# A change to a kernel

A Trainium2 kernel in Tile for eight cores. Each change is traced through the code before it is run; then its result is given, and at the end why.

## The inputs

From the reference program:

~~~python
D_MODEL = 1024
BATCH = 1
SEQ = 256
DEPTH = 2
D_FF = 2816
D_MIX = D_MODEL
POOL_CH = D_MIX // 2
POOL_WINDOWS = (2, 4, 8, 16)
POOL_GROUPS = len(POOL_WINDOWS)
POOL_GC = POOL_CH // POOL_GROUPS
CONV_CH = D_MIX - POOL_CH
CONV_WIDTH = 31
AB_IN = POOL_CH + 2 * CONV_CH
SGU_CH = D_MIX
SGU_HEADS = 8
SGU_HC = SGU_CH // SGU_HEADS
CHUNK = 128
N_EVEN = (DEPTH + 1) // 2
N_ODD = DEPTH // 2
EPS = 1e-6
kernel_name = "hybrid_pool_conv_sgu_macaron"
_drawn_inputs = setup_float32
def setup_float32(seed: int = 0) -> dict:
    key = jax.random.key(0)
    ks = iter(jax.random.split(key, 32))
    def nrm(shape, scale):
        return jax.random.normal(next(ks), shape, jnp.float32) * scale
    def gain(shape):
        return 1.0 + nrm(shape, 0.05)
    return {
        "x": nrm((BATCH, SEQ, D_MODEL), 1.0),
        "ffn1_norm": gain((DEPTH, D_MODEL)),
        "ffn1_w_in": nrm((DEPTH, D_MODEL, 2 * D_FF), D_MODEL ** -0.5),
        "ffn1_w_out": nrm((DEPTH, D_FF, D_MODEL), D_FF ** -0.5),
        "mix_norm": gain((DEPTH, D_MODEL)),
        "ffn2_norm": gain((DEPTH, D_MODEL)),
        "ffn2_w_in": nrm((DEPTH, D_MODEL, 2 * D_FF), D_MODEL ** -0.5),
        "ffn2_w_out": nrm((DEPTH, D_FF, D_MODEL), D_FF ** -0.5),
        "ab_w_in": nrm((N_EVEN, D_MODEL, AB_IN), D_MODEL ** -0.5),
        "pool_w": nrm((N_EVEN, POOL_GROUPS, POOL_GC, POOL_GC), POOL_GC ** -0.5),
        "pool_b": nrm((N_EVEN, POOL_GROUPS, POOL_GC), 0.02),
        "pool_scale": 0.5 + nrm((N_EVEN, POOL_CH), 0.05),
        "conv_w": nrm((N_EVEN, CONV_WIDTH, CONV_CH), CONV_WIDTH ** -0.5),
        "conv_b": nrm((N_EVEN, CONV_CH), 0.02),
        "conv_ln_g": gain((N_EVEN, CONV_CH)),
        "conv_ln_b": nrm((N_EVEN, CONV_CH), 0.02),
        "ab_w_out": nrm((N_EVEN, D_MIX, D_MODEL), D_MIX ** -0.5),
        "sgu_w_in": nrm((N_ODD, D_MODEL, 2 * SGU_CH), D_MODEL ** -0.5),
        "sgu_ln_g": gain((N_ODD, SGU_CH)),
        "sgu_ln_b": nrm((N_ODD, SGU_CH), 0.02),
        "sgu_w": nrm((N_ODD, SGU_HEADS, CHUNK, CHUNK), CHUNK ** -0.5),
        "sgu_b": 1.0 + nrm((N_ODD, SGU_HEADS, CHUNK), 0.05),
        "sgu_w_out": nrm((N_ODD, SGU_CH, D_MODEL), SGU_CH ** -0.5),
        "final_norm": gain((D_MODEL,)),
    }
def setup_float32(seed=0):
    import zlib
    import numpy as np
    out = dict(_drawn_inputs(seed))
    spreads = {}
    factors = {'pool_b': 7.805,
     'conv_b': 3.172,
     'conv_ln_b': 6.462,
     'sgu_ln_g': 3.727,
     'sgu_ln_b': 8.0,
     'sgu_b': 3.485}
    for name, (base, spread) in spreads.items():
        noise = np.random.default_rng([zlib.crc32(name.encode()), seed]).standard_normal(out[name].shape)
        drawn = base * np.exp(spread * noise) if base else spread * noise
        out[name] = __import__('jax').numpy.asarray(drawn.astype(out[name].dtype))
    for name, factor in factors.items():
        out[name] = (out[name] * factor).astype(out[name].dtype)
    return out
def setup_inputs():
    return {k: jnp.asarray(v).astype(jnp.bfloat16) for k, v in setup_float32(0).items()}
~~~

## The kernel

This version passes the check below. Lines that stand in the diff are not repeated here, as marked.

~~~python
import ml_dtypes
import numpy as np
import concourse.bass as bass
from concourse import mybir
EIGHT = ("core_a", "core_b", "hbm")
BF = mybir.dt.bfloat16
F32 = mybir.dt.float32
AF = mybir.ActivationFunctionType
OP = mybir.AluOpType
D, FF, FS = 1024, 2816, 352
MT = [128, 128, 96]
EPS = 1e-6
WINDOWS = (2, 4, 8, 16)
def input_shard_spec():
    return {
        "ffn1_w_out": (None, EIGHT, None),
        "ffn2_w_out": (None, EIGHT, None),
        "sgu_w": (None, EIGHT, None, None),
        "sgu_w_out": (None, EIGHT, None),
        "sgu_ln_g": (None, EIGHT),
        "sgu_ln_b": (None, EIGHT),
        "sgu_b": (None, EIGHT, None),
        "conv_w": (None, None, EIGHT),
        "conv_b": (None, EIGHT),
        "conv_ln_g": (None, EIGHT),
        "conv_ln_b": (None, EIGHT),
        "pool_w": (None, ("core_a", "core_b"), "hbm", None),
        "pool_b": (None, ("core_a", "core_b"), None),
        "pool_scale": (None, ("core_a", "core_b")),
    }
def band_matrices():
    t = np.arange(128)
    out = np.zeros((4, 128, 3, 128), np.float32)
    for g, w in enumerate(WINDOWS):
        for tt in range(128):
            lo = max(0, tt - w + 1)
            out[g, lo : tt + 1, 0, tt] = 1.0 / min(tt + 1, w)
            out[g, lo : tt + 1, 1, tt] = 1.0 / w
            for s in range(tt - w + 1, 0):
                out[g, 128 + s, 2, tt] = 1.0 / w
        out[g, t, 0, t] -= 1.0
        out[g, t, 1, t] -= 1.0
    return out.reshape(4 * 128, 384)
def kernel(tc, ins, outs):
    nc = tc.nc
    E = mybir.EngineType
    out = outs[0]
    groups = [list(range(8))]
    npbf = ml_dtypes.bfloat16
    sel_np = np.tile(np.eye(16, dtype=np.float32), (8, 1))
# ... lines 51 to 67 stand in the diff
                for n in range(2):
# ... lines 69 to 88 stand in the diff
        wab = P.tile([128, 8, 320], BF, name="wab")
        wabo_p = P.tile([128, D], BF, name="wabo_p")
        wabo_c = P.tile([64, D], BF, name="wabo_c")
        poolw = P.tile([64, 128], BF, name="poolw")
        wsg = P.tile([128, 8, 2, 128], BF, name="wsg")
        wsgo = P.tile([128, D], BF, name="wsgo")
        sgw = P.tile([128, 128], BF, name="sgw")
# ... lines 96 to 109 stand in the diff
            src = ffn_src(l)[0][k * 128:(k + 1) * 128, :].rearrange("p (g f) -> p g f", g=2)
            return dma(win[l][:, k, :, :], src[:, :, bass.ds(pid * FS, FS)])
        def load_wout(l, j):
            m = MT[j]
            return dma(wout[l][:m, j, :], ffn_src(l)[1][j * 128:j * 128 + m, :])
# ... lines 115 to 151 stand in the diff
                src = ins["sgu_w_in"][0].rearrange("(k p) (g f) -> p k g f", p=128, g=2)
                for k in range(8):
                    th.append(lambda k=k: dma(wsg[:, k, :, :], src[:, k, :, bass.ds(pid * 128, 128)]))
                th.append(lambda: dma(wsgo[:], ins["sgu_w_out"][0]))
                th.append(lambda: dma(sgw[:], ins["sgu_w"][0, 0]))
                th.append(lambda: dma(sgb_row[:], ins["sgu_b"][0]))
                th.append(lambda: dma(sgbb[:], ins["sgu_ln_b"][0, :].partition_broadcast(128)))
            else:
                for k in range(8):
                    th.append(lambda k=k: load_win(l, k))
                for j in range(3):
# ... lines 163 to 186 stand in the diff
        with tc.manual_schedule(engines={E.PE, E.DVE, E.Activation, E.Pool, E.SP}), \
                tc.collective(replica_groups=groups, shared_outs=shared, sems=n_cc) as cc:
            sem_i = [0]
            def next_sem():
                sem_i[0] += 1
                return cc.sems[sem_i[0] - 1]
            def a2a(dst, src):
                s = next_sem()
                inc = cc.remote_dma_broadcast_einops(
                    dst[:], src[:], remote_sem=s, rearrange="R (S p) f -> S (R p) f")
                cc.wait_inc(s, inc, acquire=[dst[:]])
            def allgather(dst, src, pat):
# ... lines 199 to 374 stand in the diff
                pt = psum("st", [128, 128], BF)
                nc.tensor.transpose(pt[:], msk[:], ident)
                nc.vector.tensor_copy(wT[:], pt[:])
                p2_ = psum("sel", [128, 128])
                nc.tensor.matmul(p2_[:], sgbb[:], wT[:], start=True, stop=False)
                nc.tensor.matmul(p2_[:], ones_row[:], sgb_row[:], start=False, stop=True)
                nc.vector.tensor_copy(tsg[:], p2_[:])
# ... lines 382 to 433 stand in the diff
                    return ab_slots(h)
# ... lines 435 to 471 stand in the diff
            final(1)
~~~

## The check

Each version is built for the chip and then run in the instruction-level simulator with its race detector on. The run must end, and the outputs must be finite and agree with the reference within bounds. A version can fail by a data race, a semaphore race, a deadlock, NaN or inf, wrong values, a read of memory that it has not written, or a refusal by the build. The simulator fills memory that was never written with NaN and refuses most reads of bytes that still belong to an earlier tile. Tile gives a tile its slot at its first write; tiles of one tag take their slots in the order in which the code first writes them, while other ready work may be reordered; a deadlock over slots is found when the kernel is built.

## Change 1, to the kernel above

~~~diff
--- before.py
+++ after.py
@@ -51,17 +51,14 @@
     st2_np = np.tile(np.eye(64, dtype=np.float32), (2, 1)) * 0.5
     eye_np = np.eye(128, dtype=np.float32)
     const_d = nc.inline_tensor(
-        np.concatenate([eye_np, sel_np, st2_np], axis=1).astype(npbf), name="k_consts")
+        np.concatenate([eye_np, sel_np, 0.5 * sel_np, st2_np], axis=1).astype(npbf), name="k_consts")
     band_d = nc.inline_tensor(band_matrices().astype(npbf), name="k_bands")
-    pid = nc.sync.partition_id()
+    eyef_d = nc.inline_tensor(eye_np, name="k_eyef")
     with tc.sbuf_pool(name="sb", bufs=1) as P, tc.sbuf_pool(name="wk", bufs=2) as W, \
             tc.psum_pool(name="ps", bufs=1) as PP:
-        def psum(tag, shape, dt=F32, bufs=1):
-            return PP.tile(shape, dt, tag=tag, name="ps_" + tag, bufs=bufs)
-        n_cc = 48
-        recv_a2a = {}
-        recv_ag = {}
-        recv_st = {}
+        def psum(tag, shape, dt=F32):
+            return PP.tile(shape, dt, tag=tag, name="ps_" + tag, bufs=2 if tag in "gu" else 1)
+        recv_a2a, recv_ag, recv_st, recv_rt, recv_rr = {}, {}, {}, {}, {}
         shared = []
         for h in range(2):
             for l in range(6):
@@ -69,20 +66,26 @@
                     recv_a2a[h, l, n] = P.tile([128, 512], BF, name=f"ra{h}{l}{n}")
                     shared.append(recv_a2a[h, l, n][:])
                 recv_ag[h, l] = P.tile([128, 128, 8], BF, name=f"rg{h}{l}")
-                shared.append(recv_ag[h, l][:])
+                recv_rt[h, l] = P.tile([128, 1], F32, name=f"rt{h}{l}")
+                shared += [recv_ag[h, l][:], recv_rt[h, l][:]]
+                if l < 5:
+                    recv_rr[h, l] = P.tile([128, 8, 16], F32, name=f"rr{h}{l}")
+                    shared.append(recv_rr[h, l][:])
             for m in range(2):
                 recv_st[h, m] = P.tile([128, 8, 6], F32, name=f"rs{h}{m}")
                 shared.append(recv_st[h, m][:])
+        n_cc = 68
         xt = [P.tile([128, D], BF, name=f"xt{h}") for h in range(2)]
         xown = P.tile([32, D], BF, name="xown")
-        consts = P.tile([128, 208], BF, name="consts")
+        consts = P.tile([128, 224], BF, name="consts")
         ident = consts[:, 0:128]
-        sel = consts[:, 128:144]
-        st2 = consts[:, 144:208]
-        prm = P.tile([80, 128], BF, name="prm")
+        sel = {1.0: consts[:, 128:144], 0.5: consts[:, 144:160]}
+        st2 = consts[:, 160:224]
+        eyef = P.tile([128, 128], F32, name="eyef")
+        prm0 = P.tile([56, 128], BF, name="prm0")
+        prm1 = P.tile([32, 128], BF, name="prm1")
         band = P.tile([128, 3, 128], BF, name="band")
-        win = {}
-        wout = {}
+        win, wout = {}, {}
         for l in (0, 2, 3, 5):
             win[l] = P.tile([128, 8, 2, FS], BF, name=f"win{l}")
             wout[l] = P.tile([128, 3, D], BF, name=f"wout{l}")
@@ -96,14 +99,24 @@
         sgb_row = P.tile([1, 128], BF, name="sgb_row")
         sgbb = P.tile([128, 128], BF, name="sgbb")
         convb_row = P.tile([1, 64], BF, name="convb_row")
-        ones = P.tile([128, 128], BF, name="ones")
+        ones_col = P.tile([128, 1], BF, name="ones_col")
         ones_row = P.tile([1, 128], BF, name="ones_row")
-        mhalf = P.tile([128, 16], F32, name="mhalf")
+        ones_f = P.tile([128, 128], F32, name="ones_f")
+        warm = P.tile([128, 512], BF, name="warm")
+        mhalf = P.tile([128, 1], F32, name="mhalf")
+        gvec = P.tile([128, 56], F32, name="gvec")
+        gv1 = P.tile([128, 32], F32, name="gv1")
+        pbh = P.tile([128, 1], F32, name="pbh")
+        gbuf = P.tile([128, 288], BF, name="gbuf")
+        cdiag = P.tile([128, 16, 64], BF, name="cdiag")
+        wT = P.tile([128, 128], BF, name="wT")
+        tsg = P.tile([128, 128], F32, name="tsg")
+        junk = P.tile([128, 1], F32, name="junk")
         SP = nc.sync
+        ACT = nc.scalar
         def ffn_src(l):
             i, nm = {0: (0, "ffn1"), 2: (0, "ffn2"), 3: (1, "ffn1"), 5: (1, "ffn2")}[l]
             return ins[nm + "_w_in"][i], ins[nm + "_w_out"][i]
-        pending = []
         def dma(o, i):
             return SP.dma_start(out=o, in_=i)
         def load_win(l, k):
@@ -115,37 +128,6 @@
         def load_wab(lo, hi, sec):
             src = ins["ab_w_in"][0].rearrange("(k p) f -> p k f", p=128)
             return dma(wab[:, :, lo:hi], src[:, :, bass.ds(pid * 64 + sec, 64)])
-        dma(xt[0][:], ins["x"][0, 0:128, :])
-        dma(consts[:], const_d[:, :])
-        dma(xt[1][:], ins["x"][0, 128:256, :])
-        nc.vector.memset(prm[:], 0.0)
-        for r, nm in ((0, "ffn1_norm"), (16, "mix_norm"), (32, "ffn2_norm")):
-            dma(prm[r:r + 16, :], ins[nm][:, :].rearrange("l (k p) -> (l k) p", p=128))
-        dma(prm[48:56, :], ins["final_norm"][:].rearrange("(k p) -> k p", p=128))
-        for k in range(8):
-            load_win(0, k)
-        for h in range(2):
-            dma(xown[h * 16:(h + 1) * 16, :], ins["x"][0, bass.ds(pid * 16 + h * 128, 16), :])
-        for j in range(3):
-            load_wout(0, j)
-        dma(prm[56:57, :], ins["pool_b"][0])
-        dma(prm[57:58, :], ins["pool_scale"][:, :])
-        dma(prm[58:59, 0:64], ins["conv_ln_g"][:, :])
-        dma(prm[59:60, 0:64], ins["conv_ln_b"][:, :])
-        dma(prm[60:61, :], ins["sgu_ln_g"][:, :])
-        dma(prm[61:62, :], ins["sgu_ln_b"][:, :])
-        dma(prm[64:79, :], ins["conv_w"][0, 0:30, :].rearrange("(j s) c -> j (s c)", s=2))
-        dma(prm[79:80, 0:64], ins["conv_w"][0, 30:31, :])
-        load_wab(0, 64, 512)
-        load_wab(64, 128, 512)
-        load_wab(128, 192, 1024)
-        load_wab(192, 256, 1024)
-        load_wab(256, 320, 0)
-        dma(band[:], band_d[bass.ds((pid // 2) * 128, 128), :].rearrange("p (m t) -> p m t", m=3))
-        dma(poolw[:], ins["pool_w"][0, 0])
-        dma(wabo_p[:], ins["ab_w_out"][0, bass.ds((pid // 2) * 128, 128), :])
-        dma(wabo_c[:], ins["ab_w_out"][0, bass.ds(pid * 64 + 512, 64), :])
-        dma(convb_row[:], ins["conv_b"][:, :])
         def loads_for(l):
             th = []
             if l == 4:
@@ -163,24 +145,14 @@
                     th.append(lambda j=j: load_wout(l, j))
             return th
         queue = loads_for(2) + loads_for(3) + loads_for(4) + loads_for(5)
-        def pump(ins_after, n):
+        def pump(after, n=1):
             for _ in range(n):
                 if queue:
                     d = queue.pop(0)()
                     tc.add_manual_dep(
-                        d.ins, ins_after.ins.name,
+                        d.ins, after.ins.name,
                         mybir.DependencyInfo(mybir.DependencyClass.Sync, mybir.DependencyReason.DATA),
                         reason="pace")
-        nc.vector.memset(ones[:], 1.0 / 1024.0)
-        nc.vector.memset(ones_row[:], 1.0)
-        nc.vector.memset(mhalf[:], -0.5)
-        gvec = P.tile([128, 80], F32, name="gvec")
-        gbuf = P.tile([128, 288], BF, name="gbuf")
-        nc.vector.memset(gbuf[:], 0.0)
-        cdiag = P.tile([128, 16, 64], BF, name="cdiag")
-        wT = P.tile([128, 128], BF, name="wT")
-        tsg = P.tile([128, 128], F32, name="tsg")
-        xres = {}
         def G(l):
             o = {0: 0, 1: 16, 2: 32, 3: 8, 4: 24, 5: 40, 6: 48}[l]
             return gvec[:, o:o + 8]
@@ -199,176 +171,304 @@
                 s = next_sem()
                 inc = cc.remote_dma_broadcast_einops(dst[:], src[:], remote_sem=s, repeat=pat)
                 cc.wait_inc(s, inc, acquire=[dst[:]])
-            def rsqrt(src, n, tagn):
-                r = W.tile([128, n], F32, name="rs" + tagn, tag="rs" + tagn)
-                nc.gpsimd.tensor_tensor(r[:], src, mhalf[:, 0:n], OP.pow)
+            def rsqrt(src, m, tagn):
+                r = W.tile([m, 1], F32, name="rs" + tagn, tag="rs" + tagn, bufs=4)
+                nc.gpsimd.tensor_tensor(r[:], src, mhalf[:m, :], OP.pow)
                 return r
-            xn = {}
-            def prm_setup():
-                pt = psum("sel", [128, 80], BF)
-                nc.tensor.transpose(pt[:], prm[:, :], ident[0:80, 0:80])
+            xn, xres, rrow, rtok = {}, {}, {}, {}
+            dma(xt[0][:], ins["x"][0, 0:128, :])
+            pid = SP.partition_id()
+            nc.vector.memset(warm[:], 0.0)
+            nc.vector.memset(mhalf[:], -0.5)
+            nc.vector.memset(ones_col[:], 1.0 / 1024.0)
+            nc.vector.memset(ones_row[:], 1.0)
+            nc.vector.memset(ones_f[:], 1.0)
+            nc.vector.memset(prm1[:], 0.0)
+            nc.vector.memset(gbuf[:], 0.0)
+            nc.vector.memset(junk[:], 0.0)
+            ACT.dma_start(out=consts[:], in_=const_d[:, :])
+            for r, nm in ((0, "ffn1_norm"), (16, "mix_norm"), (32, "ffn2_norm")):
+                ACT.dma_start(out=prm0[r:r + 16, :], in_=ins[nm][:, :].rearrange("l (k p) -> (l k) p", p=128))
+            ACT.dma_start(out=prm0[48:56, :], in_=ins["final_norm"][:].rearrange("(k p) -> k p", p=128))
+            ACT.activation(junk[:], mhalf[:], AF.Silu)
+            for k in range(4):
+                load_win(0, k)
+            dma(xt[1][:], ins["x"][0, 128:256, :])
+            for k in range(4, 8):
+                load_win(0, k)
+            dma(eyef[:], eyef_d[:, :])
+            for h in range(2):
+                dma(xown[h * 16:(h + 1) * 16, :], ins["x"][0, bass.ds(pid * 16 + h * 128, 16), :])
+            for j in range(3):
+                load_wout(0, j)
+            load_wab(0, 64, 512)
+            load_wab(64, 128, 512)
+            load_wab(128, 192, 1024)
+            load_wab(192, 256, 1024)
+            load_wab(256, 320, 0)
+            dma(prm1[0:1, :], ins["pool_b"][0])
+            dma(prm1[1:2, :], ins["pool_scale"][:, :])
+            dma(prm1[2:3, 0:64], ins["conv_ln_g"][:, :])
+            dma(prm1[3:4, 0:64], ins["conv_ln_b"][:, :])
+            dma(prm1[4:5, :], ins["sgu_ln_g"][:, :])
+            dma(prm1[16:31, :], ins["conv_w"][0, 0:30, :].rearrange("(j s) c -> j (s c)", s=2))
+            dma(prm1[31:32, 0:64], ins["conv_w"][0, 30:31, :])
+            dma(convb_row[:], ins["conv_b"][:, :])
+            dma(band[:], band_d[bass.ds((pid // 2) * 128, 128), :].rearrange("p (m t) -> p m t", m=3))
+            dma(poolw[:], ins["pool_w"][0, 0])
+            dma(wabo_p[:], ins["ab_w_out"][0, bass.ds((pid // 2) * 128, 128), :])
+            dma(wabo_c[:], ins["ab_w_out"][0, bass.ds(pid * 64 + 512, 64), :])
+            pw = psum("o0", [128, 512])
+            for _ in range(5):
+                nc.tensor.matmul(pw[:], warm[:, 0:128], warm[:], start=True, stop=True)
+            def prm_setup0():
+                pt = psum("g", [128, 56], BF)
+                nc.tensor.transpose(pt[:], prm0[:, :], ident[0:56, 0:56])
                 nc.vector.tensor_copy(gvec[:], pt[:])
+            def prm_setup1():
+                pt = psum("sel", [128, 32], BF)
+                nc.tensor.transpose(pt[:], prm1[:, :], ident[0:32, 0:32])
+                nc.vector.tensor_copy(gv1[:], pt[:])
+                nc.vector.tensor_scalar(pbh[:], gv1[:, 0:1], 0.5, None, OP.mult)
+                nc.vector.tensor_tensor(
+                    cdiag[:], st2.unsqueeze(1).to_broadcast([128, 16, 64]),
+                    gv1[:, 16:32].unsqueeze(2).to_broadcast([128, 16, 64]), OP.mult)
             def start(h):
+                xn[h, 0] = P.tile([128, 128, 8], BF, name=f"xn0{h}")
+                ss = W.tile([128, 1], F32, name="ss")
                 sq = W.tile([128, D], BF, name="sqs")
-                ss = W.tile([128, 1], F32, name="ss")
-                nc.scalar.activation(sq[:], xt[h][:], AF.Square, accum_out=ss[:])
+                ACT.activation(sq[:], xt[h][:], AF.Square, accum_out=ss[:])
+                pts = []
+                for n, tag in ((0, "sel"), (1, "st")):
+                    pt = psum(tag, [128, 4, 128], BF)
+                    pts.append(pt)
+                    for b in range(4):
+                        nc.tensor.transpose(pt[:, b, :], xt[h][:, (4 * n + b) * 128:(4 * n + b + 1) * 128], ident)
+                nc.vector.tensor_tensor(
+                    xn[h, 0][:, :, 0:4].rearrange("p t k -> p k t"), pts[0][:],
+                    G(0)[:, 0:4].unsqueeze(2).to_broadcast([128, 4, 128]), OP.mult)
+                for b in range(2):
+                    ACT.activation(xn[h, 0][:, :, 4 + b], pts[1][:, b, :], AF.Copy, scale=G(0)[:, 4 + b:5 + b])
+                nc.vector.tensor_tensor(
+                    xn[h, 0][:, :, 6:8].rearrange("p t k -> p k t"), pts[1][:, 2:4, :],
+                    G(0)[:, 6:8].unsqueeze(2).to_broadcast([128, 2, 128]), OP.mult)
                 ms = W.tile([128, 1], F32, name="ms1")
                 nc.vector.tensor_scalar(ms[:], ss[:], 1.0 / D, EPS, OP.mult, OP.add)
-                r = rsqrt(ms[:], 1, "1")
-                xs = W.tile([128, D], BF, name="xs")
-                nc.vector.tensor_scalar(xs[:], xt[h][:], r[:], None, OP.mult)
-                xn[h, 0] = P.tile([128, 128, 8], BF, name=f"xn0{h}")
-                for n in range(2):
-                    pt = psum(f"o{n}", [128, 4, 128], BF)
-                    for b in range(4):
-                        nc.tensor.transpose(pt[:, b, :], xs[:, (4 * n + b) * 128:(4 * n + b + 1) * 128], ident)
-                    if n == 0:
-                        nc.vector.tensor_tensor(
-                            xn[h, 0][:, :, 0:4].rearrange("p t k -> p k t"), pt[:],
-                            G(0)[:, 0:4].unsqueeze(2).to_broadcast([128, 4, 128]), OP.mult)
-                    else:
-                        for b in range(4):
-                            nc.scalar.activation(xn[h, 0][:, :, 4 + b], pt[:, b, :], AF.Copy,
-                                                 scale=G(0)[:, 4 + b:5 + b])
+                rtok[h, 0] = rsqrt(ms[:], 128, "1")
+            def start_row(h):
+                dg = W.tile([128, 128], F32, name="dg0")
+                nc.vector.tensor_scalar(dg[:], eyef[:], rtok[h, 0][:], None, OP.mult)
+                pr = psum("sel", [128, 128])
+                nc.tensor.matmul(pr[:], ones_f[:], dg[:], start=True, stop=True)
+                rrow[h, 0] = P.tile([128, 128], F32, name=f"rr0{h}")
+                nc.vector.tensor_copy(rrow[h, 0][:], pr[:])
             def start_own():
-                pt = psum("sel", [128, 8, 32], BF)
+                pt = psum("st", [128, 8, 32], BF)
                 for b in range(8):
                     nc.tensor.transpose(pt[:, b, :], xown[:, b * 128:(b + 1) * 128], ident[0:32, 0:32])
                 for h in range(2):
                     xres[h] = P.tile([128, 8, 16], F32, name=f"xr{h}i")
                     nc.vector.tensor_copy(xres[h][:], pt[:, :, h * 16:(h + 1) * 16])
-            def out_mm(h, l, parts, scale):
-                last = None
-                for n in range(2):
+            def out_slots(h, l, parts, scaled):
+                def one(n):
+                    ps_ = parts()
                     po = psum(f"o{n}", [128, 512])
-                    for j, (lhs, rhs) in enumerate(parts):
-                        last = nc.tensor.matmul(po[:], lhs, rhs[:, n * 512:(n + 1) * 512],
-                                                start=j == 0, stop=j == len(parts) - 1)
+                    for j, (lhs, rhs) in enumerate(ps_):
+                        mm = nc.tensor.matmul(po[:], lhs, rhs[:, n * 512:(n + 1) * 512],
+                                              start=j == 0, stop=j == len(ps_) - 1)
                     sb = W.tile([128, 512], BF, name=f"part{h}{n}")
+                    sc = rtok[h, l][:] if scaled else 1.0
                     if n == 0:
-                        nc.scalar.activation(sb[:], po[:], AF.Copy, scale=scale)
+                        ACT.activation(sb[:], po[:], AF.Copy, scale=sc)
                     else:
-                        nc.vector.tensor_scalar(sb[:, 0:256], po[:, 0:256], scale, None, OP.mult)
-                        nc.scalar.activation(sb[:, 256:512], po[:, 256:512], AF.Copy, scale=scale)
+                        nc.vector.tensor_scalar(sb[:, 0:256], po[:, 0:256], sc, None, OP.mult)
+                        ACT.activation(sb[:, 256:512], po[:, 256:512], AF.Copy, scale=sc)
                     a2a(recv_a2a[h, l, n], sb)
-                pump(last, 5)
-            def p1(h, l):
-                pss = psum("sel", [128, 8, 16])
-                for b in range(8):
-                    nc.tensor.matmul(pss[:, b, :], recv_a2a[h, l, b // 4][:, (b % 4) * 128:(b % 4 + 1) * 128],
-                                     sel, start=True, stop=True)
-                xnew = P.tile([128, 8, 16], F32, name=f"xr{h}{l}")
-                nc.vector.tensor_tensor(xnew[:], xres[h][:], pss[:], OP.add)
-                xres[h] = xnew
-                sq = W.tile([128, 8, 16], BF, name="sq")
-                nc.scalar.activation(sq[:], xnew[:], AF.Square)
-                xg = W.tile([128, 8, 16], F32, name="xg")
-                nc.vector.tensor_tensor(xg[:], xnew[:], G(l + 1).unsqueeze(2).to_broadcast([128, 8, 16]), OP.mult)
-                return sq, xg
-            def p2(h, l, sq, xg):
-                pst = psum("st", [128, 16])
-                for b in range(8):
-                    nc.tensor.matmul(pst[:], ones[:], sq[:, b, :], start=b == 0, stop=b == 7)
-                ms = W.tile([128, 16], F32, name="ms")
-                nc.vector.tensor_scalar(ms[:], pst[:], EPS, None, OP.add)
-                r = rsqrt(ms[:], 16, "16")
-                xs = P.tile([128, 16, 8], BF, name=f"xsend{h}{l}")
-                nc.vector.tensor_tensor(xs[:].rearrange("p t k -> p k t"), xg[:],
-                                        r[:].unsqueeze(1).to_broadcast([128, 8, 16]), OP.mult)
-                dst = recv_ag[h, l]
-                allgather(dst, xs, "R p t k -> S p (R t) k")
-                xn[h, l + 1] = dst
-            def ffn_chunk(h, l, j, ht):
+                    pump(mm)
+                return [lambda: one(0), lambda: one(1)]
+            def back(h, l):
+                st = {}
+                sl = sel[1.0 if l in (1, 4) else 0.5]
+                def p1():
+                    pss = psum("sel", [128, 8, 16])
+                    for b in range(8):
+                        nc.tensor.matmul(pss[:, b, :], recv_a2a[h, l, b // 4][:, (b % 4) * 128:(b % 4 + 1) * 128],
+                                         sl, start=True, stop=True)
+                    xnew = P.tile([128, 8, 16], F32, name=f"xr{h}{l}")
+                    nc.vector.tensor_tensor(xnew[:], xres[h][:], pss[:], OP.add)
+                    xres[h] = xnew
+                    xs = P.tile([128, 16, 8], BF, name=f"xsend{h}{l}")
+                    nc.vector.tensor_tensor(xs[:].rearrange("p t k -> p k t"), xnew[:],
+                                            G(l + 1).unsqueeze(2).to_broadcast([128, 8, 16]), OP.mult)
+                    allgather(recv_ag[h, l], xs, "R p t k -> S p (R t) k")
+                    xn[h, l + 1] = recv_ag[h, l]
+                    sq = W.tile([128, 8, 16], BF, name="sq")
+                    ACT.activation(sq[:], xnew[:], AF.Square)
+                    st["sq"] = sq
+                def p2():
+                    pst = psum("st", [16, 1])
+                    for b in range(8):
+                        nc.tensor.matmul(pst[:], st["sq"][:, b, :], ones_col[:], start=b == 0, stop=b == 7)
+                    ms = W.tile([16, 1], F32, name="ms")
+                    nc.vector.tensor_scalar(ms[:], pst[:], EPS, None, OP.add)
+                    r = rsqrt(ms[:], 16, "16")
+                    allgather(recv_rt[h, l], r, "R p o -> S (R p) o")
+                    rtok[h, l + 1] = recv_rt[h, l]
+                    if l < 5:
+                        dg = W.tile([16, 16], F32, name="dg")
+                        nc.vector.tensor_scalar(dg[:], eyef[0:16, 0:16], r[:], None, OP.mult)
+                        st["dg"] = dg
+                def p3():
+                    if l == 5:
+                        return
+                    pr = psum("st", [128, 16])
+                    nc.tensor.matmul(pr[:], ones_f[0:16, :], st["dg"][:], start=True, stop=True)
+                    rs = P.tile([128, 16], F32, name=f"rsend{h}{l}")
+                    nc.vector.tensor_copy(rs[:], pr[:])
+                    allgather(recv_rr[h, l], rs, "R p t -> S p R t")
+                    rrow[h, l + 1] = recv_rr[h, l]
+                return [p1, p2, p3]
+            def row(h, l):
+                t = rrow[h, l]
+                return t[:] if l == 0 else t[:].rearrange("p r t -> p (r t)")
+            def glu_post1(h, l, j, pg):
                 m = MT[j]
-                x = xn[h, l]
-                pg = psum("g", [128, 128], bufs=2)
-                pu = psum("u", [128, 128], bufs=2)
-                for gi, pt in ((0, pg), (1, pu)):
-                    for k in range(8):
-                        nc.tensor.matmul(pt[:m, :], win[l][:, k, gi, j * 128:j * 128 + m], x[:, :, k],
-                                         start=k == 0, stop=k == 7)
-                s = W.tile([128, 128], BF, name="silu")
-                nc.scalar.activation(s[:m, :], pg[:m, :], AF.Silu)
+                t1 = W.tile([128, 128], F32, name="t1")
+                nc.vector.tensor_tensor(t1[:m, :], pg[:m, :], row(h, l)[:m], OP.mult)
+                s = W.tile([128, 128], BF, name="silu", bufs=3)
+                ACT.activation(s[:m, :], t1[:m, :], AF.Silu)
+                return s
+            def glu_post2(ht, j, s, pu):
+                m = MT[j]
                 nc.vector.tensor_tensor(ht[:m, j, :], s[:m, :], pu[:m, :], OP.mult)
             def ffn_slots(h, l):
                 ht = W.tile([128, 3, 128], BF, name=f"ht{h}")
-                return [lambda j=j: ffn_chunk(h, l, j, ht) for j in range(3)] + [
-                    lambda: out_mm(h, l, [(ht[:MT[j], j, :], wout[l][:MT[j], j, :]) for j in range(3)], 0.5)]
-            def back(h, l):
                 st = {}
-                def a():
-                    st["v"] = p1(h, l)
-                def b():
-                    p2(h, l, *st["v"])
-                return [a, b]
+                def mm8(j, gi, pt):
+                    m = MT[j]
+                    x = xn[h, l]
+                    for k in range(8):
+                        mm = nc.tensor.matmul(pt[:m, :], win[l][:, k, gi, j * 128:j * 128 + m], x[:, :, k],
+                                              start=k == 0, stop=k == 7)
+                    return mm
+                def gate(j):
+                    pg = psum("g", [128, 128])
+                    mm = mm8(j, 0, pg)
+                    st[j] = glu_post1(h, l, j, pg)
+                    pump(mm)
+                def up(j):
+                    pu = psum("u", [128, 128])
+                    mm = mm8(j, 1, pu)
+                    glu_post2(ht, j, st[j], pu)
+                    pump(mm)
+                def parts():
+                    return [(ht[:MT[j], j, :], wout[l][:MT[j], j, :]) for j in range(3)]
+                fr = []
+                for j in range(3):
+                    fr += [lambda j=j: gate(j), lambda j=j: up(j)]
+                return fr + out_slots(h, l, parts, True)
+            def ffn0_first():
+                h, l = 0, 0
+                ht = W.tile([128, 3, 128], BF, name=f"ht{h}")
+                tags = [("g", "u"), ("g", "u"), ("o0", "o1")]
+                pt = [[psum(t, [128, 128]) for t in tt] for tt in tags]
+                for k in range(8):
+                    for j in range(3):
+                        m = MT[j]
+                        for gi in range(2):
+                            nc.tensor.matmul(pt[j][gi][:m, :], win[l][:, k, gi, j * 128:j * 128 + m],
+                                             xn[h, l][:, :, k], start=k == 0, stop=k == 7)
+                start_row(0)
+                start(1)
+                for j in (2, 0, 1):
+                    s = glu_post1(h, l, j, pt[j][0])
+                    glu_post2(ht, j, s, pt[j][1])
+                def parts():
+                    return [(ht[:MT[j], j, :], wout[l][:MT[j], j, :]) for j in (2, 0, 1)]
+                for f in out_slots(h, l, parts, True):
+                    f()
             utok = {}
-            def ab_setup():
-                nc.vector.tensor_tensor(
-                    cdiag[:], st2.unsqueeze(1).to_broadcast([128, 16, 64]),
-                    gvec[:, 64:80].unsqueeze(2).to_broadcast([128, 16, 64]), OP.mult)
             def ab_slots(h):
                 l = 1
                 st = {}
                 cols = slice(30 + h * 128, 158 + h * 128)
                 colu = slice(29 + h * 128, 157 + h * 128)
-                def m1():
+                def m_g():
                     x = xn[h, l]
-                    pg = psum("u", [128, 128], bufs=2)
+                    pg = psum("u", [128, 128])
                     for k in range(8):
-                        nc.tensor.matmul(pg[:], wab[:, k, 128:256], x[:, :, k], start=k == 0, stop=k == 7)
-                    pa = psum("g", [128, 128], bufs=2)
+                        mm = nc.tensor.matmul(pg[:], wab[:, k, 128:256], x[:, :, k], start=k == 0, stop=k == 7)
+                    t1 = W.tile([128, 128], F32, name="t1")
+                    nc.vector.tensor_tensor(t1[:], pg[:], row(h, l), OP.mult)
+                    th = W.tile([128, 128], F32, name="th")
+                    ACT.activation(th[:], t1[:], AF.Tanh, scale=0.5)
+                    st["th"] = th
+                    pump(mm)
+                def m_a():
+                    x = xn[h, l]
+                    pa = psum("g", [128, 128])
                     for k in range(8):
-                        nc.tensor.matmul(pa[:], wab[:, k, 0:128], x[:, :, k], start=k == 0, stop=k == 7)
-                    th = W.tile([128, 128], F32, name="th")
-                    nc.scalar.activation(th[:], pg[:], AF.Tanh, scale=0.5)
-                    nc.vector.scalar_tensor_tensor(gbuf[0:64, cols], th[0:64, :], 1.0, pa[0:64, :], OP.add, OP.mult)
-                    nc.vector.scalar_tensor_tensor(gbuf[64:128, colu], th[64:128, :], 1.0, pa[64:128, :], OP.add, OP.mult)
-                    pu = psum("u", [128, 64], bufs=2)
+                        mm = nc.tensor.matmul(pa[:], wab[:, k, 0:128], x[:, :, k], start=k == 0, stop=k == 7)
+                    ar = W.tile([128, 128], F32, name="ar")
+                    nc.vector.tensor_tensor(ar[:], pa[:], row(h, l), OP.mult)
+                    th = st["th"]
+                    nc.vector.scalar_tensor_tensor(gbuf[0:64, cols], th[0:64, :], 1.0, ar[0:64, :], OP.add, OP.mult)
+                    nc.vector.scalar_tensor_tensor(gbuf[64:128, colu], th[64:128, :], 1.0, ar[64:128, :], OP.add, OP.mult)
+                    pump(mm)
+                def m_u():
+                    x = xn[h, l]
+                    pu = psum("u", [128, 64])
                     for k in range(8):
-                        nc.tensor.matmul(pu[:], x[:, :, k], wab[:, k, 256:320], start=k == 0, stop=k == 7)
+                        mm = nc.tensor.matmul(pu[:], x[:, :, k], wab[:, k, 256:320], start=k == 0, stop=k == 7)
                     utok[h] = P.tile([128, 64], BF, name=f"utok{h}")
-                    nc.scalar.copy(utok[h][:], pu[:])
-                def m2():
-                    py = psum("g", [128, 64], bufs=2)
+                    ACT.activation(utok[h][:], pu[:], AF.Copy, scale=rtok[h, l][:])
+                    pump(mm)
+                def m_c():
+                    py = psum("g", [128, 64])
                     nc.tensor.matmul(py[:], ones_row[:], convb_row[:], start=True, stop=False)
                     for j in range(16):
                         o = h * 128 + 2 * j
-                        nc.tensor.matmul(py[:], gbuf[:, o:o + 128], cdiag[:, j, :], start=False, stop=j == 15)
-                    ysb = W.tile([128, 64], F32, name="ysb")
+                        mm = nc.tensor.matmul(py[:], gbuf[:, o:o + 128], cdiag[:, j, :], start=False, stop=j == 15)
                     bst = P.tile([128, 6], F32, name=f"bst{h}0")
                     nc.vector.bn_stats(bst[:], py[:])
                     allgather(recv_st[h, 0], bst, "R p s -> S p R s")
-                    nc.scalar.copy(ysb[:], py[:])
+                    ysb = W.tile([128, 64], F32, name="ysb")
+                    ACT.copy(ysb[:], py[:])
                     st["y"] = ysb
-                    pp = psum("u", [64, 128], bufs=2)
+                    pump(mm)
+                def m_p():
+                    pp = psum("u", [64, 128])
                     if h == 0:
                         nc.tensor.matmul(pp[:], utok[0][:], band[:, 0, :], start=True, stop=True)
                     else:
                         nc.tensor.matmul(pp[:], utok[1][:], band[:, 1, :], start=True, stop=False)
                         nc.tensor.matmul(pp[:], utok[0][:], band[:, 2, :], start=False, stop=True)
                     pl = W.tile([64, 128], BF, name="pl")
-                    nc.scalar.copy(pl[:], pp[:])
-                    pm = psum("u", [128, 128], bufs=2)
-                    nc.tensor.matmul(pm[:], poolw[:], pl[:], start=True, stop=True)
+                    ACT.copy(pl[:], pp[:])
+                    st["pl"] = pl
+                def m_m():
+                    pm = psum("u", [128, 128])
+                    mm = nc.tensor.matmul(pm[:], poolw[:], st["pl"][:], start=True, stop=True)
                     mp = W.tile([128, 128], BF, name="mp")
-                    nc.vector.tensor_scalar(mp[:], pm[:], pbh[:], gvec[:, 57:58], OP.add, OP.mult)
+                    nc.vector.tensor_scalar(mp[:], pm[:], pbh[:], gv1[:, 1:2], OP.add, OP.mult)
                     st["mp"] = mp
-                def m3():
+                    pump(mm)
+                def m_l():
                     mv = W.tile([128, 2], F32, name="mv")
                     nc.vector.bn_aggr(mv[:], recv_st[h, 0][:].rearrange("p r s -> p (r s)"))
                     ve = W.tile([128, 1], F32, name="ve")
                     nc.vector.tensor_scalar(ve[:], mv[:, 1:2], EPS, None, OP.add)
-                    r = rsqrt(ve[:], 1, "v")
+                    r = rsqrt(ve[:], 128, "v")
                     yn = W.tile([128, 64], BF, name="yn")
                     nc.vector.tensor_scalar(yn[:], st["y"][:], mv[:, 0:1], r[:], OP.subtract, OP.mult)
-                    pt = psum("st", [64, 128], BF)
+                    pt = psum("g", [64, 128], BF)
                     nc.tensor.transpose(pt[:], yn[:], ident)
                     mc = W.tile([64, 128], BF, name="mc")
-                    nc.scalar.activation(mc[:], pt[:], AF.Silu, bias=gvec[0:64, 59:60], scale=gvec[0:64, 58:59])
+                    ACT.activation(mc[:], pt[:], AF.Silu, bias=gv1[0:64, 3:4], scale=gv1[0:64, 2:3])
                     st["mc"] = mc
-                def m4():
-                    out_mm(h, l, [(st["mp"][:], wabo_p[:]), (st["mc"][:], wabo_c[:])], 1.0)
-                return [m1, m2, m3, m4]
+                def parts():
+                    return [(st["mp"][:], wabo_p[:]), (st["mc"][:], wabo_c[:])]
+                return [m_g, m_a, m_u, m_c, m_p, m_m, m_l] + out_slots(h, l, parts, False)
             def sgu_setup():
                 msk = W.tile([128, 128], BF, name="msk")
                 nc.gpsimd.affine_select(msk[:], sgw[:], [[-1, 128]], OP.is_ge, 0.0, base=0, channel_multiplier=1)
@@ -382,52 +482,60 @@
             def sgu_slots(h):
                 l = 4
                 st = {}
-                def m1():
+                def m_v():
                     x = xn[h, l]
-                    pv = psum("g", [128, 128], bufs=2)
+                    pv = psum("g", [128, 128])
                     for k in range(8):
-                        nc.tensor.matmul(pv[:], x[:, :, k], wsg[:, k, 1, :], start=k == 0, stop=k == 7)
+                        mm = nc.tensor.matmul(pv[:], x[:, :, k], wsg[:, k, 1, :], start=k == 0, stop=k == 7)
                     v = W.tile([128, 128], F32, name="v")
-                    nc.scalar.activation(v[:], pv[:], AF.Gelu)
+                    ACT.activation(v[:], pv[:], AF.Gelu, scale=rtok[h, l][:])
                     bst = P.tile([128, 6], F32, name=f"bst{h}1")
                     nc.vector.bn_stats(bst[:], v[:])
                     allgather(recv_st[h, 1], bst, "R p s -> S p R s")
                     st["v"] = v
-                    pu = psum("u", [128, 128], bufs=2)
+                    pump(mm)
+                def m_u():
+                    x = xn[h, l]
+                    pu = psum("u", [128, 128])
                     for k in range(8):
-                        nc.tensor.matmul(pu[:], wsg[:, k, 0, :], x[:, :, k], start=k == 0, stop=k == 7)
+                        mm = nc.tensor.matmul(pu[:], wsg[:, k, 0, :], x[:, :, k], start=k == 0, stop=k == 7)
+                    t1 = W.tile([128, 128], F32, name="t1")
+                    nc.vector.tensor_tensor(t1[:], pu[:], row(h, l), OP.mult)
                     u = W.tile([128, 128], F32, name="usg")
-                    nc.scalar.activation(u[:], pu[:], AF.Gelu)
+                    ACT.activation(u[:], t1[:], AF.Gelu)
                     st["u"] = u
-                def m2():
+                    pump(mm)
+                def m_m():
                     mv = W.tile([128, 2], F32, name="mv")
                     nc.vector.bn_aggr(mv[:], recv_st[h, 1][:].rearrange("p r s -> p (r s)"))
                     ve = W.tile([128, 1], F32, name="ve")
                     nc.vector.tensor_scalar(ve[:], mv[:, 1:2], EPS, None, OP.add)
-                    r = rsqrt(ve[:], 1, "v")
+                    r = rsqrt(ve[:], 128, "v")
                     vn = W.tile([128, 128], BF, name="vn")
                     nc.vector.tensor_scalar(vn[:], st["v"][:], mv[:, 0:1], r[:], OP.subtract, OP.mult)
-                    pm = psum("g", [128, 128], bufs=2)
+                    pm = psum("g", [128, 128])
                     nc.tensor.matmul(pm[:], vn[:], wT[:], start=True, stop=True)
                     z = W.tile([128, 128], F32, name="z")
-                    nc.vector.scalar_tensor_tensor(z[:], pm[:], gvec[:, 60:61], tsg[:], OP.mult, OP.add)
+                    nc.vector.scalar_tensor_tensor(z[:], pm[:], gv1[:, 4:5], tsg[:], OP.mult, OP.add)
                     zu = W.tile([128, 128], BF, name="zu")
                     nc.vector.tensor_tensor(zu[:], z[:], st["u"][:], OP.mult)
                     st["zu"] = zu
-                def m3():
-                    out_mm(h, l, [(st["zu"][:], wsgo[:])], 1.0)
-                return [m1, m2, m3]
+                def parts():
+                    return [(st["zu"][:], wsgo[:])]
+                return [m_v, m_u, m_m] + out_slots(h, l, parts, False)
             def final(h):
                 x = xn[h, 6]
+                r = rtok[h, 6]
                 osb = P.tile([128, D], BF, name=f"osb{h}")
                 for n in range(2):
                     pt = psum(f"o{n}", [128, 4, 128], BF)
                     for b in range(4):
                         nc.tensor.transpose(pt[:, b, :], x[:, :, 4 * n + b], ident)
+                    flat = pt[:].rearrange("p a b -> p (a b)")
                     if n == 0:
-                        nc.vector.tensor_copy(osb[:, 0:512], pt[:].rearrange("p a b -> p (a b)"))
+                        nc.vector.tensor_scalar(osb[:, 0:512], flat, r[:], None, OP.mult)
                     else:
-                        nc.scalar.copy(osb[:, 512:1024], pt[:].rearrange("p a b -> p (a b)"))
+                        ACT.activation(osb[:, 512:1024], flat, AF.Copy, scale=r[:])
                 SP.dma_start(out=out[0, h * 128:(h + 1) * 128, :], in_=osb[:])
             def front(h, l):
                 if l == 1:
@@ -435,37 +543,44 @@
                 if l == 4:
                     return sgu_slots(h)
                 return ffn_slots(h, l)
-            prm_setup()
+            PLAN = {0: "fffbffbffb", 1: "ffbfbfbffffff", 4: "fbfbbfff"}
+            def merge(f, b, plan):
+                f, b = list(f), list(b)
+                for ch in plan:
+                    q = f if ch == "f" else b
+                    if q:
+                        q.pop(0)()
+                for q in (b, f):
+                    while q:
+                        q.pop(0)()
+            def plan(l):
+                return PLAN.get(l, "fffbffbfbf")
+            prm_setup0()
             start(0)
-            start(1)
+            ffn0_first()
             start_own()
-            pbh = P.tile([128, 1], F32, name="pbh")
-            nc.vector.tensor_scalar(pbh[:], gvec[:, 56:57], 0.5, None, OP.mult)
+            start_row(1)
             for l in range(6):
-                fa = front(0, l)
-                bb = back(1, l - 1) if l else []
-                fa[0]()
+                if l:
+                    merge(front(0, l), back(1, l - 1), plan(l))
                 if l == 0:
-                    ab_setup()
-                fa[1]()
-                if bb:
-                    bb[0]()
-                fa[2]()
-                if bb:
-                    bb[1]()
-                for f in fa[3:]:
-                    f()
+                    prm_setup1()
                 if l == 3:
                     sgu_setup()
-                fb = front(1, l)
-                ba = back(0, l)
-                fb[0]()
-                fb[1]()
-                ba[0]()
-                fb[2]()
-                ba[1]()
-                for f in fb[3:]:
-                    f()
+                f = front(1, l)
+                if l == 3:
+                    o = f[5]
+                    def pre(o=o):
+                        o()
+                        ACT.activation(junk[:], mhalf[:], AF.Gelu)
+                    f[5] = pre
+                if l == 4:
+                    o = f[1]
+                    def post(o=o):
+                        o()
+                        ACT.activation(junk[:], mhalf[:], AF.Silu)
+                    f[1] = post
+                merge(f, back(0, l), plan(l))
             final(0)
             for f in back(1, 5):
                 f()
~~~

### Trace

1. The hunks in diff order.
 - Constants: a `0.5 * sel_np` block and an fp32 `k_eyef`; `psum` takes `bufs` from the tag.
 - New shared receives `recv_rt` and `recv_rr`; `n_cc` goes from 48 to 68.
 - `prm` becomes `prm0` (56 rows) and `prm1` (32 rows); `gvec` and `gv1` follow. New tiles include `warm`, `ones_f`, `ones_col`, `eyef` and `junk`.
 - The loads move inside the scheduled region, some onto ACT; `pid` is assigned there.
 - `pump` takes one load per call.
 - `rsqrt` takes a row count; `start`, `start_row`, `out_slots`, `back` and `ffn0_first` defer the RMS factor.
 - The mixers are split into slots; `final` scales by `r`; `merge` and `PLAN` interleave fronts with backs.

2. Constants. The widths are 128+16+16+64 = 224, matching `consts`. The slices 128:144, 144:160 and 160:224 match that order. `0.5` is exact in bf16. `sel` is now keyed by 1.0 and 0.5, and its only use is `sl = sel[1.0 if l in (1, 4) else 0.5]`. The old 0.5 on the FFN output is therefore kept.

3. PSUM banks. `tag in "gu"` is true for "g" and "u" only, so banks are 2+2 plus o0, o1, sel and st: eight in all. The largest tile is [128,512] fp32, one bank. Six accumulations are open at once in `ffn0_first`, under tags g,u,g,u,o0,o1. Does a `start` clear another's bits? Each group has its own tile and bank, and the Trainium skill's PSUM page limits that clear to one bank.

4. Slot order there. Warmup `pw` uses o0 and `prm_setup0` uses g; both end earlier. While all six are held, `start_row(0)` and `start(1)` take only sel and st. Posts run j = 2, 0, 1, so o0 and o1 are read before `out_slots` rewrites them. The sel tile of `start(0)` is read by DVE before `start_row` needs it, and that DVE op waits on nothing later. No cycle appears.

5. Parameters. `prm0` rows 0:16, 16:32, 32:48 and 48:56 are all written by ACT DMAs, and the transpose with `ident[0:56, 0:56]` gives [128,56]. `G` reaches 48+8 = 56. `prm1` is zeroed whole, then rows 0–4 and 16–31 are loaded. The readers agree: pool bias 0, pool scale 1, conv gain 2, conv bias 3, SGU gain 4, taps 16:32. Row 31 columns 64:128 stay zero, so the absent tap 31 contributes nothing. `sgu_ln_b` is no longer in `prm1`, but `sgbb` supplies it.

6. Late `pid`. Does any use precede `pid = SP.partition_id()`? `queue` is built earlier, but every `bass.ds(pid ...)` there sits inside a lambda or a called helper, and the first call, `load_win(0, 0)`, follows the assignment. It closes.

7. Prefetch count: does each weight load come before its reader in program order? The queue has 11+11+12+11 = 45 entries. `ffn0_first` pumps 2; `front(1,0)` pumps 6+2 = 8, total 10. Each `ab_slots` pumps in m_g, m_a, m_u, m_c, m_m and twice in out: 7, so 24 after l=1. Layer 2 needs 11 by then. Layer 3 needs 22, and 24+16 = 40 are issued. `sgu_setup` during l=3 needs 34. Layer 5 needs 45, and 40+16 exceeds that. Every load is in place.

8. Semaphores. a2a uses 2·6·2 = 24, the activation gathers 12, `recv_rt` 12, `recv_rr` 10 (l < 5), statistics 4: 62 of 68. Each is used once and each receive buffer written once. There is no increment for another wait to meet.

9. Shapes of the new gathers. `r` is [16,1], and "R p o -> S (R p) o" gives [128,1]. Token index is R·16+p, the order a2a splits tokens in (`S p` with p = 16). `rs` [128,16] becomes `recv_rr` [128,8,16], flattened as (r t): the same token order. `xs` gathers as (R t). All three agree.

10. Row broadcast. `matmul(pr, ones_f, dg)` sums k of 1·diag(r)[k,t], which is r[t] on every partition; for the small one, `ones_f[0:16, :]` with [16,16] gives [128,16]. `eyef` is loaded by SP before either use. The operands are fp32 in SBUF.

11. Algebra. `pst` is sq.T @ (1/1024), [16,1]; EPS is added and the power taken. FFN: silu(g·r)·u, then out times `rtok` by token, equal to silu(g·r)·(u·r) through `wout`. AB: tanh(0.5·g·r) and `ar = a·r`; `utok` is token-major, scaled by `rtok`; out is unscaled. SGU: v uses `rtok`, u uses `row`, out is unscaled. `final` multiplies by `rtok[h, 6]`, set from `recv_rt[h, 5]`. For l=0, `rtok` comes from `ss`/D+EPS and xn holds x·gain. All are consistent.

12. Python order in the loop. Is `xn`, `rtok` or `rrow` for (h,l) read before its back set it? `front(0,l)` merges with `back(1,l-1)`, after `back(0,l-1)` was exhausted in the previous trip; `front(1,l)` follows `back(1,l-1)`. `merge` drains both lists whatever the plan length: l=1 has 9 fronts against 10 "f" letters, guarded by `if q`. At the end, `final(0)`, `back(1,5)`, `final(1)` is right; p3 returns at l=5. `start_own` sets `xres` before the first `back`.

13. Slots in W. `silu` has three buffers and at most one waits between gate and up. `rs1` needs two of four; `rs16` tiles die after `dg` and the send. `t1`, `ysb`, `mp`, `mc`, `v` and `usg` have two each, one live per half. Nothing is held across more later first writes of its own tag than its buffers allow.

14. Bank sharing by two engines: in `start`, ACT reads `pts[1][:, 0:2]` while DVE reads `[:, 2:4]`. Both belong to one tile, whose same-bank accesses by two engines Tile serialises.

15. Operand legality. Pool's pow reads `ms`, `ve` and `mhalf`, all SBUF. DVE ops have one PSUM input: `pg` with `row`, `pu` with `s`, `pss` with `xres`. Scalar operands are fp32 [m,1]. Transposes write unit-step bf16 of even length. ACT DMAs are plain copies. `junk` reads `mhalf`, which is set earlier.

16. Conv buffer: `gbuf` is zeroed first. Half 0 reads columns up to 157; partitions 64–127 at column 157 hold zero or half-1 data, weighted by the zero tap. Finite either way.

17. SBUF growth is about 7 KiB, with `xs` removed; the large tiles (win 44 KiB, wout 24, receives near 55) leave room for it.

18. Weighing. No fault was found. The riskiest new access is the read of `recv_rt`/`recv_rr` as scale factors; it is closed by the separate semaphore and `cc.wait_inc(s, inc, acquire=[dst[:]])`. Residual doubt lies in how the builder takes a [16,1] remote broadcast and a `partition_id` inside the region. The forecast is a pass.

Verdict before the run: it passes the check (chance of passing: 80 in 100).

### Result

The version deadlocked.

~~~text
concourse.bass_interp.DeadlockException: Deadlock detected!
Tile ps_sel_354 (needed by I-355, InstMatmult from kernel.py::246) is waiting for a slot of tag 'sel' of pool 'ps' (bufs=1); all of that tag's slots are held by ps_sel_346.
Tile rr00_348 (needed by I-349, InstTensorCopy from kernel.py::264) is waiting for a slot of tag 'rr00' (without tag= or offset=, a tile's tag is its name) of pool 'sb' (bufs=1); all of that tag's slots are held by rr00_107.
If the tiles on a line above must be live at the same time, raise bufs= for their tag or give some of them another tag.
Core 0, ins I-356, InstMatmult from kernel.py::246 deadlocked waiting for instruction I-355, InstMatmult from kernel.py::246 to start in instruction I-356
Core 0, ins I-357, InstMatmult from kernel.py::246 deadlocked waiting for instruction I-356, InstMatmult from kernel.py::246 to start in instruction I-357
Core 0, ins I-362, InstMatmult from kernel.py::246 deadlocked waiting for instruction I-360, InstMatmult from kernels/tile_own_a
~~~

## Trying a fix

The second slot line is the root. A tile without `tag=` or `offset=` takes its name as its tag. Change 1 names `recv_rr[h, l]` `rr{h}{l}` and the row of `start_row` `rr0{h}`, both in pool sb with bufs=1. `recv_rr[0, 0]` (rr00_107) holds the slot for its later gather and read, while `start_row(0)` asks for rr00_348. Its copy, I-349, cannot start, so the `pr` tile ps_sel_346 is never read out, and ps_sel_354, the sel tile of `start(1)`, waits with I-355. The engine lines follow from that; the last is cut. `start_row(1)` repeats the slip: `rr01` is also `recv_rr[0, 1]`. Each row must live beside the receives, so it needs a slot of its own; renaming the local tile mends both halves and leaves the shared buffers alone. The other printed name patterns of pool sb do not meet.

~~~diff
--- before.py
+++ after.py
@@ -261,5 +261,5 @@
                 pr = psum("sel", [128, 128])
                 nc.tensor.matmul(pr[:], ones_f[:], dg[:], start=True, stop=True)
-                rrow[h, 0] = P.tile([128, 128], F32, name=f"rr0{h}")
+                rrow[h, 0] = P.tile([128, 128], F32, name=f"rrow0{h}")
                 nc.vector.tensor_copy(rrow[h, 0][:], pr[:])
             def start_own():
~~~

With `rrow00` and `rrow01` as separate tags, the copy of `pr` gets its slot at once, sel is released, and `start(1)` can write its tile. The two own slots add 512 bytes each per partition, small beside the room left. No other held slot shows in the printed order. What remains is what the deadlock hid: the small gathers of `r`, the paced loads and the values of the deferred factor. A pass is likelier than not. Chance of passing: 77 in 100.

The patched version passed the check.

The run confirms that the shared names caused the deadlock and that no second fault lay behind it for the check; the patched version was not run on a chip. The rename cures the fault: both rows get slots of their own and no order is added. It gives up no overlap and no part of the change, only SBUF space. The `rr01` collision is mended by the same line, but no run tested it alone.

## Why change 1 failed

The message itself states the deciding rule: a tile without `tag=` or `offset=` takes its name as its tag. The pool "sb" is opened with `bufs=1`, so equal names there mean one slot.

The receive buffer cannot leave that slot early. Its reader is `row(0, 1)` in layer 1, fed by p3 of `back(0, 0)`, which needs layer 0's output. Layer 0's `glu_post1` reads `row(0, 0)`, the very tile that waits.

Before the change neither `recv_rr` nor a row tile existed, so no printed names met.

On a chip. The build stops while the instructions are being ordered, so no program exists and nothing reaches a chip.

The trace in hindsight. Step 4 is the wrong one, in the conclusion it ends on: "No cycle appears." What it says of the sel tile of `start(0)` holds. The step followed "sel" from `start(0)` to `start_row(0)`, but not on from `start_row(0)` to `start(1)`. That second handover depends on `nc.vector.tensor_copy(rrow[h, 0][:], pr[:])`, whose destination needs a slot as well. Only the PSUM tags were considered.

Step 13 checked slots in W alone. No step visited the tags of P, so two tiles of one name were taken for two buffers. Writing out `rr0{h}` and `rr{h}{l}` over their loop values would have shown both collisions, and the patched version changes nothing but that one name.

Step 18 named `recv_rr` among the riskiest reads but closed it by its semaphore, which says nothing of slots. The counts of 62 semaphores, 45 loads and 10 "f" letters hold on recount.

To carry over. When a change adds tiles with formatted names to a `bufs=1` pool and gives them no `tag=`, `offset=` or `bufs=` of their own, expand every name over its loop values and compare them with the other names in that pool: equal names share one slot, which is a fault where both tiles must be live at the same time. Follow a single-slot PSUM tile to its reader, and ask whether that reader's destination can get its slot.
